# A change to a kernel

A Trainium2 kernel in raw Bass for eight cores. Each change is traced through the code before it is run; then its result is given, and at the end why.

## The inputs

From the reference program:

~~~python
D_MODEL = 1024
BATCH = 1
SEQ = 2048
DEPTH = 1
CHUNK = 64
HEAD_DIM = 64
N_HEADS_A = 8
KV_A = 2
GROUP_A = N_HEADS_A // KV_A
WINDOW = 128
WINDOW_CHUNKS = WINDOW // CHUNK
N_HEADS_B = 8
Q_BLOCK = 128
WIDTH_A = N_HEADS_A * HEAD_DIM
WIDTH_B = N_HEADS_B * HEAD_DIM
MIX_WIDTH = WIDTH_A + WIDTH_B
D_FF = ((8 * D_MODEL + 3 * 256 - 1) // (3 * 256)) * 256
SPLITS = (WIDTH_A, KV_A * HEAD_DIM, KV_A * HEAD_DIM, WIDTH_B, WIDTH_B, WIDTH_B, N_HEADS_B)
IN_COLS = sum(SPLITS)
EPS = 1e-6
ATTN_SCALE = HEAD_DIM ** -0.5
NEG_INF = -1e30
kernel_name = 'hybrid_swa_sink_fox_adaln_block'
_drawn_inputs = setup_inputs
def setup_inputs(seed: int = 0) -> dict:
    key = jax.random.key(seed)
    ks = jax.random.split(key, 16)
    nrm = jax.random.normal
    D = D_MODEL
    return {
        'x': nrm(ks[0], (BATCH, SEQ, D), jnp.float32),
        'c': nrm(ks[1], (BATCH, D), jnp.float32),
        'w_ada': nrm(ks[2], (DEPTH, D, 6 * D), jnp.float32) * D ** -0.5,
        'b_ada': 0.02 * nrm(ks[3], (DEPTH, 6 * D), jnp.float32),
        'g_norm_mix': 1.0 + 0.02 * nrm(ks[4], (DEPTH, D), jnp.float32),
        'w_in': nrm(ks[5], (DEPTH, D, IN_COLS), jnp.float32) * D ** -0.5,
        'b_forget': jax.random.uniform(ks[6], (DEPTH, N_HEADS_B), jnp.float32, 1.0, 4.0),
        'sinks': 0.5 * nrm(ks[7], (DEPTH, N_HEADS_A), jnp.float32),
        'g_grp_a': 1.0 + 0.02 * nrm(ks[8], (DEPTH, WIDTH_A), jnp.float32),
        'g_grp_b': 1.0 + 0.02 * nrm(ks[9], (DEPTH, WIDTH_B), jnp.float32),
        'w_out': nrm(ks[10], (DEPTH, MIX_WIDTH, D), jnp.float32) * MIX_WIDTH ** -0.5,
        'g_norm_ffn': 1.0 + 0.02 * nrm(ks[11], (DEPTH, D), jnp.float32),
        'w_gate_up': nrm(ks[12], (DEPTH, D, 2 * D_FF), jnp.float32) * D ** -0.5,
        'w_down': nrm(ks[13], (DEPTH, D_FF, D), jnp.float32) * D_FF ** -0.5,
        'g_final': 1.0 + 0.02 * nrm(ks[14], (D,), jnp.float32),
    }
def setup_inputs(seed=0):
    import zlib
    import numpy as np
    out = dict(_drawn_inputs(seed))
    spreads = {}
    factors = {'g_norm_mix': 4.794,
     'sinks': 8.0,
     'g_grp_a': 7.115,
     'g_grp_b': 7.728,
     'g_norm_ffn': 4.846,
     'g_final': 2.917}
    for name, (base, spread) in spreads.items():
        noise = np.random.default_rng([zlib.crc32(name.encode()), seed]).standard_normal(out[name].shape)
        drawn = base * np.exp(spread * noise) if base else spread * noise
        out[name] = __import__('jax').numpy.asarray(drawn.astype(out[name].dtype))
    for name, factor in factors.items():
        out[name] = (out[name] * factor).astype(out[name].dtype)
    return out
~~~

## The kernel

This version passes the check below. Parts that the changes do not touch are left out, as marked.

~~~python
from contextlib import ExitStack
import concourse.bass as bass
from concourse import mybir
from concourse.alu_op_type import AluOpType as ALU
F32 = mybir.dt.float32
F32R = mybir.dt.float32r
ACT = mybir.ActivationFunctionType
AXX = mybir.AxisListType.X
CORES = 8
P = 128
D = 1024
S = 2048
HD = 64
HA, KVA, HB = 8, 2, 8
# ... lines 15 to 32 left out
NG = S // GROUP
# ... lines 34 to 70 left out
class Plan:
    TILES_V = 6
    def __init__(self):
        self.dense = ([("q", n) for n in range(4)] + [("ka",)] + [("va", i) for i in range(3)]
# ... lines 75 to 80 left out
        tick = {job: n for n, job in enumerate(self.dense)}
        base = [tick["v", g, 0, 0] for g in range(NG)]
        self.base = base
        self.units = [("a", 0, j, s) for j in range(4) for s in range(2)]
        at = [tick["va", 1] + u for u in range(8)]
        for g in range(NG):
            slots = range(2) if g < NG // 2 else range(1)
            starts = ([base[g] + 8 + 2 * n for n in range(8)] if g < NG // 2 else
                      [base[g] + 8, base[g] + 10, base[g] + 15, base[g] + 17])
# ... lines 90 to 108 left out
        U += [(("ka",), 1), (("va",), 2)]
# ... lines 110 to 112 left out
                  (("v", g, 1, 0), 0), (("v", g, 1, 1), 1), (("k", g, 2), 2), (("k", g, 3), 0)]
        self.wunits = U
        self.wunit = {key: n for n, (key, _) in enumerate(U)}
        def last_tick(key):
            if key[0] == "q":
                return tick[key]
            if key[0] == "ka":
                return tick["ka",]
            if key[0] == "va":
                return tick["va", 2]
            if key[0] == "v":
                return tick["v", key[1], key[2], 3]
            return tick["k", key[1], key[2], 1]
        self.w_free = []
        held = {}
        for n, (key, slot) in enumerate(U):
            self.w_free.append(held.get(slot))
            held[slot] = last_tick(key)
        NT = max(max(c_at), len(self.dense) - 1) + 2
        extra = {n: [] for n in range(NT)}
        loads = {n: [] for n in range(NT)}
        place = 0
        for n in range(3, len(U)):
            place = max(place, self.w_free[n] + 1)
            extra[place].append(("w", n))
            if n + 2 < len(U):
                loads[place + 1].append(("raw", n + 2))
        self.halves = [("own", 0, OWN, 2), ("halo", 0, P, 1)] + [("g", g, HALF, (2 * g + i) % 3) for g in range(NG) for i in range(2)]
# ... lines 141 to 153 stand in the diff
                extra[h32 + i].append(("h32", n, i))
            for i in range(2):
                extra[hl + i].append(("hl", n, i))
            if n + 2 < self.NH:
                loads[hl + 3].append(("x", n + 2))
        self.slot_free = {3: tick["va", 2], 4: tick["q", 7]}
        for n in range(5, self.NH):
            hs = n - 2
            self.slot_free[n] = tick["k", (hs - 3) // 2, 3, (hs - 3) % 2]
        self.stats = [(0, 3)] + [(3 + 4 * g, 4) for g in range(NG)]
        for g, first in {2: 2, 3: 6, 4: base[0]}.items():
            for i in range(4):
                b = self.stats[g][0] + i
                extra[first + i].append(("sq", b))
                if b + 2 < self.stats[-1][0] + 4:
                    loads[first + i + 1].append(("st", b + 2))
            extra[first + 4].append(("rs", g))
        self.rt_at = {8: 2, 12: 3, base[0] + 7: 4}
        for t, g in self.rt_at.items():
            loads[t].append(("rsave", g))
            loads[t + 1].append(("rload", g))
        self.gates_at = {base[g] + 6: g for g in range(NG)}
        for g in range(NG):
            extra[base[g] + 4].append(("f", g))
            loads[base[g] + 6].append(("nf", g))
        for u, (kind, g, p, s) in enumerate(self.units):
            if kind == "b" and s == (1 if g < NG // 2 else 0):
                extra[at[u] - 1].append(("mk", u))
        self.LATE = [3, 4, 2, 5]
        NLATE = DT * len(self.LATE)
        self.late_sum_at = {}
        extra[base[0] + 7].append(("late0", 0))
        for v, first in enumerate((base[0] + 9, base[1] + 3, base[2] + 8, base[3] + 2)):
            for i in range(DT):
                n = v * DT + i
                extra[first + i].append(("lp", n))
                if n + 2 < NLATE:
                    loads[first + i + 1].append(("late_in", n + 2))
            self.late_sum_at[first + DT] = v
            extra[first + DT].append(("late1", v))
        for u in range(self.NU):
            kind, g = self.units[u][0:2]
            when = at[u - 3] + 1 if u >= 3 else 0
            if kind == "b":
                when = max(when, base[g] + 6)
            loads[when].append(("bias", u))
        out = []
        for k in range(NT):
            if 0 < k <= len(self.dense):
# ... lines 203 to 206 left out
            out += [("rt", at_[k]) for at_ in [self.rt_at] if k in at_]
# ... lines 208 to 216 left out
            out += extra[k] + loads[k]
        self.items = out
        self.acc = ["tab", "mod"]
        for item in out:
            if item[0] == "job":
                self.acc.append(self.dense[item[1]])
            elif item[0] == "C":
                self.acc.append(("c", item[1]))
            elif item[0] == "G":
                self.acc.append(("g", item[1]))
            elif item[0] == "rt":
                self.acc.append(("rt", item[1]))
            elif item[0] == "L":
                v = item[1]
                if self.LATE[v] in (3, 4):
                    self.acc.append(("l", v, 0))
                else:
                    self.acc += [("l", v, 0), ("l", v, 1)]
        self.A = {job: n for n, job in enumerate(self.acc)}
def stage_mix(k, d, y, gate_row, ahead, base):
    nc = k.nc
    plan = Plan()
    A, NU, units, dense = plan.A, plan.NU, plan.units, plan.dense
    NACC = 3
    NSLOT = 3
    N_ADA, ADA_RING = DT, 5
    top = [base]
# ... lines 244 to 283 left out
    rs_sb = at("stat_rows", [4, P])
# ... lines 285 to 287 left out
    before = at("forget_before", [P, HB, 4])
# ... lines 289 to 293 left out
    ss, var, rstd, rt = (at("stat_" + n, [P, 20]) for n in ("sum", "var", "rstd", "tmp"))
    mx, mo, negm, diff, alpha, dn = (at("at_" + n, [P, NU, 2]) for n in ("max", "old", "neg", "diff", "alpha", "den"))
    m_run, den_run, dtmp, rden = (at("run_" + n, [P, 2, HB]) for n in ("max", "den", "tmp", "inv"))
    assert top[0] <= 229368, top[0]
    with ExitStack() as st:
        acc = k.banks("p_acc", NACC, st)
        sc = k.banks("p_sc", 2, st)
        tp = k.banks("p_tp", 2, st)
        o = k.banks("p_o", 1, st)[0]
    one = lambda names: {n: k.sem(n) for n in names.split()}
    E = one("c_in consts_in c_ready ones_set ada_acc mod_ready rt_done rs_ready "
            "job_done job_hi job_free s_done l_done m_ready d_ready e_done alpha_ready t_done h_done lo_done p_done r_done "
            "w_hi w_lo small scaled hi_f lo_f t1 h32 h_hi_slow h_lo_slow sq_done v_set r_set rs_done ln_done rs_saved "
# ... lines 307 to 311 left out
    hi_jobs = [n for n, job in enumerate(plan.acc) if job[0] in ("q", "ka", "va", "v", "k")]
# ... lines 313 to 341 left out
    def raw_src(n):
# ... lines 343 to 345 left out
        i = {"q": lambda: key[1], "ka": lambda: 8, "va": lambda: 9, "v": lambda: 10 + key[3], "k": lambda: 12 + key[2]}[key[0]]()
        return d["w_pan"][i]
    def job_out(job, bank):
# ... lines 349 to 353 left out
        if job[0] == "va":
# ... lines 355 to 373 left out
            if seq >= 0:
                g, p = divmod(seq, NPAIR)
                u = max(u for u, unit in enumerate(units) if unit[0:3] == ("b", g, p))
                eng.wait_ge(E["p_done"], plan.first_piece[u + 1])
            elif NPAIR * job[1] + 2 * job[2] >= 4:
                eng.wait_ge(E["s_done"], 8)
    with nc.Block() as block:
        @block.sync
        def _(sp):
            def load_x(n):
                kind, g, w, _ = plan.halves[n]
                src = d["x_halo"] if kind == "halo" else d["x_half"][0 if kind == "own" else n - 1]
                if n >= 2:
                    if n - 2 < plan.FAST:
                        sp.wait_ge(E["lo_f"], (n - 1) * DT)
                    else:
                        sp.wait_ge(E["h_lo_slow"], 2 * slow_index(n - 2) + 2)
                sp.dma_start(xs[n % 2][:, :, 0:w], src.rearrange("p (t n) -> p t n", t=DT)).then_inc(x_in[n % 2], 16)
            def load_st(b):
                if b >= 2:
                    sp.wait_ge(E["sq_done"], b - 1)
                sp.dma_start(misc[b % 2][:, :], d["x_tok"][b * P:(b + 1) * P, :]).then_inc(st_in[b % 2], 16)
            def load_raw(n):
                if n >= 2:
                    sp.wait_ge(E["w_lo"], n - 1)
                sp.dma_start(raw[n % 2][:, 0:DT * unit_width(n)], raw_src(n)).then_inc(raw_in[n % 2], 16)
            def load_ada(s):
                if s >= ADA_RING:
# ... lines 402 to 408 stand in the diff
                n = plan.stats[g][1]
                sp.wait_ge(E["rs_saved"], 16 * (g + 1))
                if g == 2:
                    sp.wait_ge(E["scaled"], 2 * DT)
                elif g == 3:
                    sp.wait_ge(E["scaled"], 4 * DT)
                elif g == 4:
                    sp.wait_ge(E["t1"], 2)
                src = d["rs_rows"][g, 0:n, :].rearrange("n p -> (n p)").partition_broadcast(P)
                sp.dma_start(rr[g % 2][:, 0:n * P], src).then_inc(rr_in[g % 2], 16)
            def load_late(n):
                v, t = divmod(n, DT)
                if n >= 2:
                    sp.wait_ge(E["late_acc"], n - 1)
                col = plan.LATE[v] * D
                sp.dma_start(misc[n % 2][:, :], a_view[:, t, col:col + D]).then_inc(late_in[n % 2], 16)
            def load_bias(u):
                kind, g, j, s = units[u]
                if u >= 3:
                    sp.wait_ge(E["l_done"], u - 2)
                if kind == "a":
                    src, dst = d["band"][s, j], bias[u % 3][:, :, 0:2 * P]
                else:
                    src, dst = d["nf_rows"][g, 2 * j:2 * j + 2, :].partition_broadcast(P), bias[u % 3][:, :, :]
                    sp.wait_ge(E["nf_saved"], 16 * (g + 1))
                sp.dma_start(dst, src).then_inc(bias_in[u % 3], 16)
            vectors = [(V_GMIX, d["g_norm_mix"].rearrange("o (t p) -> (o t) p", p=P)),
                       (V_GFFN, d["g_norm_ffn"].rearrange("o (t p) -> (o t) p", p=P)),
# ... lines 437 to 442 left out
                      (sink8[:, :, :].rearrange("p j h -> p (j h)"), d["sinks"].to_broadcast([P, HA]))]
            sp.dma_start(c_col[:, :], d["c"].rearrange("o (p t) -> p (o t)", t=DT)).then_inc(E["c_in"], 16)
            for dst, src in first:
                sp.dma_start(dst, src).then_inc(E["consts_in"], 16)
            load_ada(0)
            load_ada(1)
            load_st(0)
            load_st(1)
            load_ada(2)
            load_ada(3)
            load_st(2)
            load_ada(4)
            load_x(0)
            load_ada(5)
            load_raw(0)
            for dst, src in consts:
                sp.dma_start(dst, src).then_inc(E["consts_in"], 16)
            load_ada(6)
            save_rstd(0)
            load_raw(1)
            load_ada(7)
            load_rstd(0)
            load_x(1)
            load_raw(2)
            for b in range(3, 7):
                load_st(b)
            load_raw(3)
            load_x(2)
            load_raw(4)
            load_st(7)
            load_st(8)
            save_rstd(1)
            load_rstd(1)
            load_x(3)
            for item in plan.items:
                if item[0] == "x" and item[1] >= 4:
                    load_x(item[1])
                elif item[0] == "st" and item[1] >= 9:
                    load_st(item[1])
                elif item[0] == "raw" and item[1] >= 5:
                    load_raw(item[1])
                elif item[0] == "rsave":
                    save_rstd(item[1])
                elif item[0] == "rload":
                    load_rstd(item[1])
                elif item[0] == "bias":
                    load_bias(item[1])
                elif item[0] == "nf":
                    g = item[1]
                    sp.wait_ge(E["nf_ready"], g + 1)
                    sp.dma_start(d["nf_rows"][g].rearrange("h (b t) -> (h b) t", t=P), nf_sb[:, :]).then_inc(E["nf_saved"], 16)
                    if g:
                        sp.wait_ge(E["masked"], (0, 4, 8, 12)[g])
                    sp.dma_start(mask[:, :], d["masks"][g]).then_inc(E["mask_in"], 16)
                elif item[0] == "late_in":
                    load_late(item[1])
                elif item[0] == "late0" or item[0] == "late1" and item[1] < 3:
                    v = 0 if item[0] == "late0" else item[1] + 1
                    sp.wait_ge(E["late_cleared"], v + 1)
                    col = plan.LATE[v] * D
                    sp.dma_start(late[0:1, :], d["b_ada"][:, col:col + D]).then_inc(E["late_in_row"], 16)
                    if v == 0:
                        sp.wait_ge(E["sq_done"], LAST_ST)
                        load_late(0)
# ... lines 507 to 511 left out
        def _(pool):
# ... lines 513 to 520 left out
            for item in plan.items:
                if item[0] == "w":
                    low_w(item[1])
                elif item[0] == "t1":
# ... lines 525 to 528 left out
                    nc.gpsimd.tensor_tensor(xs[n % 2][:, :, :], xs[n % 2][:, :, :],
                                            rows.unsqueeze(1).to_broadcast([P, DT, HALF]), ALU.mult).then_inc(E["t1"], 1)
                elif item[0] == "hl":
                    _, n, i = item
                    hh, hl, w = h_parts(n)
                    rows = slice(i * DT // 2, (i + 1) * DT // 2)
                    pool.wait_ge(E["h_hi_slow"], 2 * slow_index(n) + i + 1)
                    nc.gpsimd.tensor_tensor(hl[:, rows, :], xs[n % 2][:, rows, :], f32(hh[:, rows, :]), ALU.subtract)\
# ... lines 537 to 543 left out
                elif item[0] == "late0" or item[0] == "late1" and item[1] < 3:
# ... lines 545 to 547 left out
                    else:
                        last = ("l", v - 1, 0 if plan.LATE[v - 1] in (3, 4) else 1)
                        pool.wait_ge(E["job_free"], A[last] + 1)
                    nc.gpsimd.memset(late[:, :], 0.0).then_inc(E["late_cleared"], 1)
        @block.tensor
        def _(pe):
            def bank_of(n):
                if n >= NACC:
                    pe.wait_ge(E["job_free"], n - NACC + 1)
                return acc[n % NACC]
# ... lines 558 to 562 left out
            def rows_of_rstd(g, bank):
                c0, n = plan.stats[g]
                pe.wait_ge(E["rs_done"], g + 1)
                return nc.tensor.transpose(bank[0:n, 0:P], rstd[:, c0:c0 + n], k.ident[:, :])
            pe.wait_ge(E["consts_in"], 16 * 6)
            nc.tensor.transpose(acc[0][:, 0:V_ROWS], table[:, :], k.ident[0:V_ROWS, 0:V_ROWS]).then_inc(E["job_done"], 1)
            nc.tensor.matmul(acc[1][:, 0:2 * DT], b_rows[:, :], k.ident[0:2 * DT, 0:2 * DT], start=True, stop=False)
            pe.wait_ge(E["c_ready"], 1)
            for s in range(N_ADA):
                pe.wait_ge(ada_in[s % ADA_RING], load_count(s, ADA_RING))
                for i in range(2 * DT):
                    last = nc.tensor.matmul(acc[1][:, i:i + 1], ada[s % ADA_RING][:, i * P:(i + 1) * P], k.c_act[:, s:s + 1],
                                            start=False, stop=s == N_ADA - 1 and i == 2 * DT - 1)
                last.then_inc(E["ada_acc"] if s < N_ADA - 1 else E["job_done"], 1)
                if s == 5:
                    rows_of_rstd(0, tp[0]).then_inc(E["rt_done"], 1)
# ... lines 579 to 584 left out
            def job(tick):
                job = dense[tick]
                n = A[job]
                bank = bank_of(n)
                if job[0] in ("q", "ka"):
                    wh, wl, need = w_parts(job)
                    pe.wait_ge(E["w_lo"], need)
                    for t in range(DT):
                        if tick == 0:
# ... lines 594 to 601 left out
                elif job[0] == "va":
                    i = job[1]
                    wh, wl, need = w_parts(("va",))
                    pe.wait_ge(E["w_lo"], need)
                    cols = slice(i * P, (i + 1) * P)
                    hh, hl = (own_hi[:, :, cols], own_lo[:, :, cols]) if i < 2 else (halo_hi[:, :, :], halo_lo[:, :, :])
                    for t in range(DT):
                        last = split_product(nc, bank[:, 0:P], hh[:, t, :], hl[:, t, :], wh[:, t, :], wl[:, t, :],
                                             t == 0, t == DT - 1)
                elif job[0] == "v":
                    _, g, pn, b = job
                    hh, hl, n_half = group_half(g, b // 2)
# ... lines 614 to 619 left out
                    for t in range(DT):
                        last = split_product(nc, out, hh[:, t, cols], hl[:, t, cols], w_hi[:, slot:slot + 2, t, 0:w],
                                             w_lo[:, slot:slot + 2, t, 0:w], t == 0, t == DT - 1)
                else:
                    _, g, p, x = job
                    hh, hl, n_half = group_half(g, x)
# ... lines 626 to 628 left out
                    for t in range(DT):
                        last = split_product(nc, bank[:, 0:HALF], wh[:, t, :], wl[:, t, :], hh[:, t, :], hl[:, t, :],
                                             t == 0, t == DT - 1)
                last.then_inc(E["job_done"], 1)
            def scores(u):
# ... lines 634 to 637 left out
                if kind == "a":
                    pe.wait_ge(E["job_free"], max(A["q", j], A["ka",]) + 1)
# ... lines 640 to 644 left out
                else:
                    pe.wait_ge(E["job_free"], max(A["q", 4 + j], A["k", g, j, 1]) + 1)
# ... lines 647 to 652 left out
            def transposes(q):
# ... lines 654 to 662 left out
                for i in range(4):
                    last = nc.tensor.transpose(tp[q % 2][:, i * P:(i + 1) * P], src[i], k.ident[:, :])
                last.then_inc(E["t_done"], 1)
            def products(q):
# ... lines 667 to 672 left out
                if kind == "a":
                    pe.wait_ge(E["job_free"], A["va", 2] + 1)
# ... lines 675 to 678 left out
                else:
                    pe.wait_ge(E["job_free"], A["v", g, j // 2, 3] + 1)
                    tile = (NPAIR * g + j) % Plan.TILES_V
                    for i in range(4):
                        last = nc.tensor.matmul(o[:, hd * 2 * P:(hd + 1) * 2 * P], v_b[:, tile, i, hd, :], part(i),
                                                start=i == 0, stop=i == 3)
                last.then_inc(E["p_done"], 1)
            def combine(u):
                n = A["c", u]
                pe.wait_ge(E["r_done"], u + 1)
                bank = bank_of(n)
                for hd in range(2):
                    last = nc.tensor.matmul(bank[:, hd * HD:(hd + 1) * HD], out_t[u % 2][:, hd, :], halves[:, :], start=True, stop=True)
                last.then_inc(E["job_done"], 1)
            def gates(g):
                n = A["g", g]
                pe.wait_ge(E["g_ready"], g + 1)
                bank = bank_of(n)
                flat = lg[:, :, :].rearrange("p h b -> p (h b)")
                nc.tensor.matmul(bank[0:HB * 4, 0:P], flat, upto[:, :], start=True, stop=False)
                nc.tensor.matmul(bank[0:HB * 4, 0:P], before[:, :, :].rearrange("p h b -> p (h b)"), k.ones[:, :], start=False, stop=True)
                nc.tensor.matmul(bank[:, P:P + HB], k.ones[:, :], total[:, :], start=True, stop=True).then_inc(E["job_done"], 1)
            def late_total(v):
                pe.wait_ge(E["late_acc"], (v + 1) * DT)
                if plan.LATE[v] in (3, 4):
                    columns(A["l", v, 0], late, DT)
                else:
                    for half in range(2):
                        bank = bank_of(A["l", v, half])
                        nc.tensor.matmul(bank[:, :], k.ones[:, :], late[:, half * 512:(half + 1) * 512], start=True, stop=True)\
                          .then_inc(E["job_done"], 1)
# ... lines 710 to 716 stand in the diff
                elif item[0] == "S":
                    scores(item[1])
                elif item[0] == "T":
                    transposes(item[1])
                elif item[0] == "P":
                    products(item[1])
                elif item[0] == "C":
                    combine(item[1])
                elif item[0] == "G":
                    gates(item[1])
                elif item[0] == "L":
                    late_total(item[1])
        @block.scalar
        def _(act):
            def square(b):
                act.wait_ge(st_in[b % 2], load_count(b, 2))
                nc.scalar.activation(misc[b % 2][:, :], misc[b % 2][:, :], ACT.Square, accum_out=ss[:, b:b + 1])\
                   .then_inc(E["sq_done"], 1)
            def root(g):
                c0, n = plan.stats[g]
                act.wait_ge(E["v_set"], g + 1)
                nc.scalar.activation(rt[:, c0:c0 + n], var[:, c0:c0 + n], ACT.Ln).then_inc(E["ln_done"], 1)
                act.wait_ge(E["ln_done"], g + 1)
                nc.scalar.activation(rstd[:, c0:c0 + n], rt[:, c0:c0 + n], ACT.Exp, scale=-0.5).then_inc(E["r_set"], 1)
            def high_w(n):
                slot, w = plan.wunits[n][1], unit_width(n)
                act.wait_ge(raw_in[n % 2], load_count(n, 2))
                if plan.w_free[n] is not None:
                    act.wait_ge(E["job_done"], A[dense[plan.w_free[n]]] + 1)
                nc.scalar.activation(w_hi[:, slot, :, 0:w], raw_part(n), ACT.Copy).then_inc(E["w_hi"], 1)
            def high_fast(n, rows=range(DT)):
                hh, _, w = h_parts(n)
                if n in plan.slot_free:
                    act.wait_ge(E["job_done"], A[dense[plan.slot_free[n]]] + 1)
                for t in rows:
                    act.wait_ge(E["scaled"], n * DT + t + 1)
                    nc.scalar.activation(hh[:, t, 0:w], xs[n % 2][:, t, 0:w], ACT.Identity, bias=k.mod[:, t:t + 1])\
                       .then_inc(E["hi_f"], 1)
            act.wait_ge(E["c_in"], 16)
            nc.scalar.activation(k.c_act[:, :], c_col[:, :], ACT.Silu).then_inc(E["c_ready"], 1)
            for b in range(3):
                square(b)
            root(0)
            high_w(0)
            high_w(1)
            high_w(2)
            high_fast(0)
            high_fast(1)
            for b in range(3, 7):
                square(b)
            root(1)
            for item in plan.items:
                if item[0] == "sq":
                    square(item[1])
                elif item[0] == "rs":
                    root(item[1])
                elif item[0] == "w":
                    high_w(item[1])
                elif item[0] == "hf":
                    high_fast(item[1], range(2 * item[2], 2 * item[2] + 2))
                elif item[0] == "h32":
                    _, n, i = item
                    act.wait_ge(E["t1"], slow_index(n) + 1)
                    for t in range(2 * i, 2 * i + 2):
                        last = nc.scalar.activation(xs[n % 2][:, t, :], xs[n % 2][:, t, :], ACT.Identity, bias=k.mod[:, t:t + 1],
                                                    scale=k.a_mix[:, t:t + 1])
                    last.then_inc(E["h32"], 1)
                elif item[0] == "hl":
                    _, n, i = item
                    rows = slice(i * DT // 2, (i + 1) * DT // 2)
                    act.wait_ge(E["h32"], 4 * (slow_index(n) + 1))
                    act.wait_ge(E["job_done"], A[dense[plan.slot_free[n]]] + 1)
                    nc.scalar.activation(h_parts(n)[0][:, rows, :], xs[n % 2][:, rows, :], ACT.Copy).then_inc(E["h_hi_slow"], 1)
                elif item[0] == "ev":
                    n = A[dense[item[1]]]
                    src, hi, _ = job_out(dense[item[1]], acc[n % NACC])
                    readers_done(act, dense[item[1]])
                    act.wait_ge(E["job_done"], n + 1)
                    nc.scalar.activation(hi, src, ACT.Copy).then_inc(E["job_hi"], 1)
                elif item[0] == "split":
                    q = item[1]
                    act.wait_ge(E["t_done"], q + 1)
                    if q >= 3:
                        act.wait_ge(E["p_done"], q - 2)
                    nc.scalar.activation(pt[q % 3][:, :, 0, :], tp[q % 2][:, :].rearrange("p (j q) -> p j q", q=P), ACT.Copy)\
# ... lines 802 to 823 left out
        def _(dve):
# ... lines 825 to 830 left out
            def variance(g):
                c0, n = plan.stats[g]
                dve.wait_ge(E["sq_done"], c0 + n)
                nc.vector.tensor_scalar(var[:, c0:c0 + n], ss[:, c0:c0 + n], 1.0 / D, EPS, ALU.mult, ALU.add).then_inc(E["v_set"], 1)
            def newton(g):
                c0, n = plan.stats[g]
                c = slice(c0, c0 + n)
                dve.wait_ge(E["r_set"], g + 1)
                small(nc.vector.tensor_tensor(rt[:, c], rstd[:, c], rstd[:, c], ALU.mult))
                after_small()
                small(nc.vector.tensor_tensor(rt[:, c], rt[:, c], var[:, c], ALU.mult))
                after_small()
                small(nc.vector.tensor_scalar(rt[:, c], rt[:, c], -0.5, 1.5, ALU.mult, ALU.add))
                after_small()
                nc.vector.tensor_tensor(rstd[:, c], rstd[:, c], rt[:, c], ALU.mult).then_inc(E["rs_done"], 1)
            def h_fast(n, ts=range(DT)):
                hh, hl, w = h_parts(n)
# ... lines 848 to 851 left out
                def low(t):
                    dve.wait_ge(E["hi_f"], n * DT + t + 1)
                    nc.vector.scalar_tensor_tensor(hl[:, t, 0:w], x[:, t, 0:w], k.mod[:, t:t + 1], f32(hh[:, t, 0:w]),
                                                   ALU.add, ALU.subtract).then_inc(E["lo_f"], 1)
                for t in ts:
                    nc.vector.scalar_tensor_tensor(x[:, t, 0:w], x[:, t, 0:w], k.a_mix[:, t:t + 1], rows, ALU.mult, ALU.mult)\
                      .then_inc(E["scaled"], 1)
                    if t >= ts.start + 2:
                        low(t - 2)
                low(ts.stop - 2)
                low(ts.stop - 1)
            nc.vector.memset(k.ones[:, :], 1.0).then_inc(E["ones_set"], 1)
            small(nc.vector.memset(before[:, :, 0], 0.0))
            def keep_rows(g, bank):
                n = plan.stats[g][1]
                if g:
                    dve.wait_ge(E["rs_saved"], 16 * g)
                return nc.vector.tensor_copy(rs_sb[0:n, :], bank[0:n, 0:P])
            dve.wait_ge(E["job_done"], 1)
            nc.vector.tensor_copy(k.cols[:, :], acc[0][:, 0:V_ROWS]).then_inc(E["job_free"], 1)
            variance(0)
            newton(0)
            dve.wait_ge(E["rt_done"], 1)
            keep_rows(0, tp[0]).then_inc(E["rs_ready"], 1)
            dve.wait_ge(E["consts_in"], 16 * 10)
            small(nc.vector.tensor_scalar(sink8[:, :, :], sink8[:, :, :], INV_SCALE, None, ALU.mult))
            dve.wait_ge(E["job_free"], 1)
            dve.wait_ge(E["job_done"], 2)
            nc.vector.tensor_copy(k.mod[:, 0:2 * DT], acc[1][:, 0:2 * DT]).then_inc(E["job_free"], 1)
            dve.wait_ge(E["job_free"], 2)
            nc.vector.scalar_tensor_tensor(k.a_mix[:, :], k.mod[:, DT:2 * DT], 1.0, k.cols[:, V_GMIX:V_GMIX + DT], ALU.add, ALU.mult)\
              .then_inc(E["mod_ready"], 1)
            dve.wait_ge(E["mod_ready"], 1)
            h_fast(0)
            h_fast(1)
            variance(1)
            newton(1)
            dve.wait_ge(E["rt_done"], 2)
            keep_rows(1, tp[1]).then_inc(E["rs_ready"], 1)
            def head_cols(u):
                kind, g, j, s = units[u]
                return slice(2 * j, 2 * j + 2)
            def logits(u):
                kind, g, j, s = units[u]
                w = 2 * P if kind == "a" else GROUP
                hc = head_cols(u)
                old = None
                if kind == "a":
                    old = sink8[:, j, :]
                elif g:
                    after_small()
                    dve.wait_ge(E["job_free"], A["g", g - 1] + 1)
                    small(nc.vector.tensor_tensor(mo[:, u, :], m_run[:, s, hc], del8[:, g - 1, hc], ALU.add))
                    old = mo[:, u, :]
                if u >= 2:
                    dve.wait_ge(E["t_done"], plan.first_piece[u - 1])
                if kind == "b" and s == (1 if g < NG // 2 else 0):
                    dve.wait_ge(E["masked"], 1 + len([v for v in range(u) if units[v][0] == "b"
                                                      and units[v][3] == (1 if units[v][1] < NG // 2 else 0)]))
                else:
                    dve.wait_ge(bias_in[u % 3], load_count(u, 3))
                dve.wait_ge(E["s_done"], u + 1)
                for hd in range(2):
                    last = nc.vector.tensor_tensor_reduce(out=prob[u % 2][:, hd, 0:w], in0=sc[hd][:, 0:w], in1=bias[u % 3][:, hd, 0:w],
                                                          scale=1.0, scalar=INV_SCALE * NEG * 4, op0=ALU.add, op1=ALU.max,
                                                          accum_out=mx[:, u, hd:hd + 1])
                last.then_inc(E["l_done"], 1)
                dve.wait_ge(E["l_done"], u + 1)
                if kind == "a":
                    small(nc.vector.tensor_tensor(mo[:, u, :], mx[:, u, :], old, ALU.max))
# ... lines 922 to 934 left out
            def add_parts(u):
                dve.wait_ge(E["p_done"], plan.first_piece[u + 1])
                if u >= 2:
                    dve.wait_ge(E["job_done"], A["c", u - 2] + 1)
                nc.vector.reduce_sum(out_t[u % 2][:, :, :], o[:, :].rearrange("p (h a q) -> p h q a", h=2, a=2), AXX)\
                  .then_inc(E["r_done"], 1)
            def output(u):
                kind, g, j, s = units[u]
                n = A["c", u]
                bank = acc[n % NACC]
# ... lines 945 to 948 left out
                if kind == "a":
                    dve.wait_ge(E["alpha_ready"], D_AT[u])
                    small(nc.vector.tensor_tensor(dtmp[:, s, hc], dn[:, u, :], alpha[:, u, :], ALU.add))
                    after_small()
                    small(nc.vector.reciprocal(inv, dtmp[:, s, hc]))
# ... lines 954 to 958 left out
                    last.then_inc(E["job_free"], 1)
                    return
                both = y[:, s, col[0]:col[0] + 2 * HD]
                if g == 0:
# ... lines 963 to 965 left out
                    nc.vector.tensor_copy(both, bank[:, 0:2 * HD]).then_inc(E["job_free"], 1)
# ... lines 967 to 969 left out
                small(nc.vector.tensor_tensor(dtmp[:, s, hc], den_run[:, s, hc], alpha[:, u, :], ALU.mult))
                after_small()
                small(nc.vector.tensor_tensor(den_run[:, s, hc], dtmp[:, s, hc], dn[:, u, :], ALU.add))
# ... lines 973 to 980 left out
                last.then_inc(E["job_free"], 1)
                if last_group:
                    dve.wait_ge(E["job_free"], n + 1)
                    for hd in range(2):
                        part = y[:, s, col[hd]:col[hd] + HD]
                        nc.vector.tensor_scalar(part, part, inv[:, hd:hd + 1], None, ALU.mult)
            def forget(g):
                dve.wait_ge(E["f_act"], 3 * (g + 1))
                if g:
                    dve.wait_ge(E["job_done"], A["g", g - 1] + 1)
                small(nc.vector.scalar_tensor_tensor(lg[:, :, :], lg[:, :, :], 0.0, lsoft[:, :, :], ALU.min, ALU.subtract))
                for b in range(3):
                    after_small()
                    small(nc.vector.tensor_tensor(before[:, :, b + 1], before[:, :, b], lg[:, :, b], ALU.add))
                after_small()
                nc.vector.tensor_tensor(total[:, :], before[:, :, 3], lg[:, :, 3], ALU.add).then_inc(E["g_ready"], 1)
            def forget_bias(g):
                n = A["g", g]
                bank = acc[n % NACC]
                dve.wait_ge(E["job_done"], n + 1)
                if g:
                    dve.wait_ge(E["nf_saved"], 16 * g)
                nc.vector.tensor_scalar(nf_sb[:, :], bank[0:HB * 4, 0:P], -INV_SCALE, None, ALU.mult).then_inc(E["nf_ready"], 1)
                nc.vector.tensor_scalar(del8[:, g, :], bank[:, P:P + HB], INV_SCALE, None, ALU.mult).then_inc(E["job_free"], 1)
            for item in plan.items:
                if item[0] == "rs":
                    variance(item[1])
                    newton(item[1])
                elif item[0] == "hf":
                    h_fast(item[1], range(2 * item[2], 2 * item[2] + 2))
# ... lines 1011 to 1019 stand in the diff
                    src, hi, lo = job_out(job, acc[n % NACC])
                    dve.wait_ge(E["job_hi"], HI[n] + 1)
                    if job[0] == "v" and job[2] == 0:
                        if job[3] == 0 and job[1]:
                            dve.wait_ge(E["job_done"], A["g", job[1] - 1] + 1)
                        nc.vector.tensor_tensor(lg[:, :, job[3]], acc[n % NACC][:, 4 * HD:4 * HD + HB], b_f[:, :], ALU.add)\
                          .then_inc(E["logit_ready"], 1)
                    nc.vector.tensor_sub(lo, src, f32(hi)).then_inc(E["job_free"], 1)
                elif item[0] == "split":
                    q = item[1]
                    dve.wait_ge(E["h_done"], q + 1)
                    nc.vector.tensor_sub(pt[q % 3][:, :, 1, :], tp[q % 2][:, :].rearrange("p (j q) -> p j q", q=P),
                                         f32(pt[q % 3][:, :, 0, :])).then_inc(E["lo_done"], 1)
                elif item[0] == "logits":
                    logits(item[1])
                elif item[0] == "R":
                    add_parts(item[1])
                elif item[0] == "C":
                    output(item[1])
                elif item[0] == "f":
                    forget(item[1])
                elif item[0] == "G":
                    forget_bias(item[1])
                elif item[0] == "lp":
                    n = item[1]
                    v, t = divmod(n, DT)
                    if t == 0:
# ... lines 1047 to 1052 left out
                elif item[0] == "L":
                    v = item[1]
                    vec = plan.LATE[v]
                    if vec in (3, 4):
                        n = A["l", v, 0]
                        dve.wait_ge(E["job_done"], n + 1)
                        nc.vector.tensor_copy(k.mod[:, vec * DT:(vec + 1) * DT], acc[n % NACC][:, 0:DT]).then_inc(E["job_free"], 1)
                    else:
                        dve.wait_ge(E["h_lo_slow"], 2 * (plan.NH - plan.FAST))
                        for half in range(2):
                            n = A["l", v, half]
                            dve.wait_ge(E["job_done"], n + 1)
                            nc.vector.tensor_copy(gate_row[vec // 3][:, half * 512:(half + 1) * 512],
                                                  acc[n % NACC][:, :]).then_inc(E["job_free"], 1)
                    if vec == 4:
                        dve.wait_ge(E["job_free"], A["l", v, 0] + 1)
                        nc.vector.scalar_tensor_tensor(k.a_ffn[:, :], k.mod[:, 4 * DT:5 * DT], 1.0, k.cols[:, V_GFFN:V_GFFN + DT],
                                                       ALU.add, ALU.mult)
def stage_output(k, d, y, gate_row, ahead):
# ... lines 1072 to 1074 left out
    NT = OWN // P
# ... lines 1076 to 1090 left out
    with ExitStack() as st:
# ... lines 1092 to 1104 left out
        ssq, root, inv = (k.sbuf("o_" + n, [P, 2 * NT], F32, st) for n in ("ssq", "root", "inv"))
        bank = k.banks("o_bank", NBANK, st)
        tp = k.banks("o_tp", 2, st)
# ... lines 1108 to 1112 left out
        names = ("y_sq", "y_sq_dve", "y_root", "y_inv", "y_scaled", "tp", "t_hi", "t_lo", "mix", "mixed", "x1",
# ... lines 1114 to 1144 left out
        with nc.Block() as block:
# ... lines 1146 to 1161 left out
            def _(pe):
# ... lines 1163 to 1165 left out
                def transposes(n, pieces):
                    pe.wait_ge(S_["t_lo"], max(0, min(n - 1, TA)))
                    pe.wait_ge(S_["act_lo"], max(0, n - 1 - TA))
                    for i, piece in enumerate(pieces):
                        last = nc.tensor.transpose(tp[n % 2][:, i * P:(i + 1) * P], piece, k.ident[:, :])
                    last.then_inc(S_["tp"], 1)
# ... lines 1172 to 1266 left out
            def _(act):
# ... lines 1268 to 1278 left out
                nc.scalar.activation(root[:, :], ssq[:, :], ACT.Sqrt, bias=k.eps[:, 0:1], scale=1.0 / WA).then_inc(S_["y_root"], 1)
                def high_y(e):
                    i, rows, _ = group(e)
                    act.wait_ge(S_["tp"], e + 1)
                    for q, t in enumerate(range(rows.start, rows.stop)):
                        last = nc.scalar.activation(t_hi[:, t, i * P:(i + 1) * P], tp[e % 2][:, q * P:(q + 1) * P], ACT.Copy,
# ... lines 1285 to 1289 left out
                def norm(i):
# ... lines 1291 to 1294 left out
                    nc.scalar.activation(root[:, i:i + 1], ssq[:, i:i + 1], ACT.Sqrt, bias=k.eps[:, 0:1], scale=1.0 / D)\
                       .then_inc(S_["x_root"], 1)
                def silu(j, i):
                    w, m = ffn[j][1], SEQ[j, 0, i]
                    act.wait_ge(S_["ffn"], m + 1)
                    if j >= 2:
                        act.wait_ge(S_["tp"], TA + ffn[j - 1][0] // P)
# ... lines 1302 to 1314 left out
                def act_high(j, b):
                    c, w = ffn[j]
                    t = c // P + b
                    if b < w // P:
                        act.wait_ge(S_["tp"], TA + t + 1)
                        nc.scalar.activation(act_hi[:, t, :], tp[(TA + t) % 2][:, 0:OWN], ACT.Copy).then_inc(S_["act_hi"], 1)
# ... lines 1321 to 1330 left out
                nc.scalar.activation(root[:, NT:NT + 1], k.eps[:, 0:1], ACT.Sqrt)
# ... lines 1332 to 1334 left out
                for i in range(NT):
# ... lines 1336 to 1338 left out
                    nc.scalar.activation(root[:, i:i + 1], ssq[:, i:i + 1], ACT.Sqrt, bias=k.eps[:, 0:1], scale=1.0 / D)\
                       .then_inc(S_["f_root"], 1)
            @block.vector
            def _(dve):
# ... lines 1343 to 1353 left out
                nc.vector.reciprocal(inv[:, :], root[:, :]).then_inc(S_["y_inv"], 1)
# ... lines 1355 to 1357 left out
                def low_y(e):
                    i, rows, _ = group(e)
                    dve.wait_ge(S_["t_hi"], e + 1)
                    for q, t in enumerate(range(rows.start, rows.stop)):
                        cols = slice(i * P, (i + 1) * P)
                        last = nc.vector.scalar_tensor_tensor(t_lo[:, t, cols], tp[e % 2][:, q * P:(q + 1) * P],
# ... lines 1364 to 1378 left out
                def scaled_x(e):
                    _, rows, _ = group(e)
                    dve.wait_ge(S_["tp"], e + 1)
                    dve.wait_ge(S_["t_lo"], max(TX, e - 1))
                    for q, t in enumerate(range(rows.start, rows.stop)):
                        last = nc.vector.tensor_scalar(h_tmp[e % 2][:, q, :], tp[e % 2][:, q * P:(q + 1) * P], k.a_ffn[:, t:t + 1],
# ... lines 1385 to 1392 left out
                for i in range(NT):
                    dve.wait_ge(S_["x_root"], i + 1)
                    nc.vector.reciprocal(inv[:, i:i + 1], root[:, i:i + 1]).then_inc(S_["x_inv"], 1)
# ... lines 1396 to 1405 left out
                def act_low(j, b):
                    c, w = ffn[j]
                    t = c // P + b
                    if b < w // P:
                        dve.wait_ge(S_["act_hi"], t + 1)
                        nc.vector.tensor_sub(act_lo[:, t, :], tp[(TA + t) % 2][:, 0:OWN], f32(act_hi[:, t, :]))\
# ... lines 1412 to 1430 left out
                for i in range(NT):
                    residual(i, gate_row[1], S_["down"], S_["scaled"], S_["x2"])
                    dve.wait_ge(S_["f_root"], i + 1)
                    nc.vector.reciprocal(inv[:, i:i + 1], root[:, i:i + 1]).then_inc(S_["f_inv"], 1)
# ... lines 1435 to 1439 left out
def build(nc, d):
# ... lines 1441 to 1443 left out
    with ExitStack() as stack:
        k = Core(nc, stack)
        y = k.sbuf("y", [P, 2, D], F32, stack)
        base = nc.sbuf_base
        gate_row = [k.sbuf(f"gate_row{s}", [P, D], F32, stack) for s in range(2)]
        ahead = Ahead(k, stack)
        stage_mix(k, d, y, gate_row, ahead, base)
# ... lines 1451 to 1519 left out
~~~

## The check

Each version is built for the chip and then run in the instruction-level simulator with its race detector on. The run must end, and the outputs must be finite and agree with the reference within bounds. A version can fail by a data race, a semaphore race, a deadlock, NaN or inf, wrong values, a read of memory that it has not written, or a refusal by the build. The simulator fills memory that was never written with NaN and refuses most reads of bytes that still belong to an earlier tile.

## Change 1, to the kernel above

~~~diff
--- before.py
+++ after.py
@@ -141,13 +141,13 @@
         self.NH = len(self.halves)
         self.FAST = 4
         for i in range(4):
-            extra[i].append(("hf", 2, i))
+            extra[4 + i].append(("hf", 2, i))
             extra[tick["va", 2] + 1 + i].append(("hf", 3, i))
         own_free = tick["q", 7]
-        loads[4].append(("x", 4))
+        loads[tick["va", 2] + 1].append(("x", 4))
         loads[own_free + 1].append(("x", 5))
-        for n, (t1, h32, hl) in {4: (own_free - 3, own_free - 2, own_free + 2), 5: (base[0] + 5, base[0] + 6, base[0] + 15),
-                                 6: (base[0] + 7, base[0] + 10, base[1]), 7: (base[1] + 3, base[1] + 4, base[1] + 15),
+        for n, (t1, h32, hl) in {4: (own_free - 1, own_free, own_free + 4), 5: (base[0] + 5, base[0] + 6, base[0] + 15),
+                                 6: (base[0] + 8, base[0] + 10, base[1]), 7: (base[1] + 3, base[1] + 4, base[1] + 15),
                                  8: (base[1] + 5, base[1] + 8, base[2]), 9: (base[2] + 2, base[2] + 3, base[2] + 15)}.items():
             extra[t1].append(("t1", n))
             for i in range(4):
@@ -402,7 +402,10 @@
                     sp.wait_ge(E["ada_acc"], s - ADA_RING + 1)
                 sp.dma_start(ada[s % ADA_RING][:, :], a_view[:, s, 0:2 * D]).then_inc(ada_in[s % ADA_RING], 16)
             def save_rstd(g):
-                sp.wait_ge(E["rs_ready"], g + 1)
+                if g < 2:
+                    sp.wait_ge(E["rs_ready"], g + 1)
+                else:
+                    sp.wait_ge(E["job_free"], A["rt", g] + 1)
                 n = plan.stats[g][1]
                 sp.dma_start(d["rs_rows"][g, 0:n, :], rs_sb[0:n, :]).then_inc(E["rs_saved"], 16)
             def load_rstd(g):
@@ -710,7 +713,7 @@
             for item in plan.items:
                 if item[0] == "job":
                     job(item[1])
-                    if item[1] == 2:
+                    if item[1] == 3:
                         rows_of_rstd(1, tp[1]).then_inc(E["rt_done"], 1)
                 elif item[0] == "rt":
                     rows_of_rstd(item[1], bank_of(A["rt", item[1]])).then_inc(E["job_done"], 1)
@@ -1011,9 +1014,7 @@
                 elif item[0] == "rt":
                     g = item[1]
                     dve.wait_ge(E["job_done"], A["rt", g] + 1)
-                    keep_rows(g, acc[A["rt", g] % NACC]).then_inc(E["rs_ready"], 1)
-                    dve.wait_ge(E["rs_ready"], g + 1)
-                    nc.vector.tensor_copy(dtmp[0:1, 0, 0:1], rs_sb[0:1, 0:1]).then_inc(E["job_free"], 1)
+                    keep_rows(g, acc[A["rt", g] % NACC]).then_inc(E["job_free"], 1)
                 elif item[0] == "ev":
                     job = dense[item[1]]
                     n = A[job]
~~~

### Trace

1. The hunks, in order.
 - (a) `hf` of half 2 moves from ticks 0..3 to 4..7. `("x", 4)` moves from tick 4 to `tick["va", 2] + 1`. `t1/h32/hl` of half 4 move two ticks later, and `t1` of half 6 moves one tick later. This touches `xs`, `h` slots, `scaled`, `hi_f`, `lo_f`, `t1`, `h32`, `h_lo_slow`.
 - (b) `save_rstd(g)` waits on `job_free >= A["rt", g] + 1` for g >= 2, and on `rs_ready` only for g = 0, 1.
 - (c) On the PE queue, `rows_of_rstd(1, tp[1])` moves from behind job 2 to behind job 3. This touches PSUM `tp[1]` and `rt_done`.
 - (d) On the DVE, the `rt` item's copy now increments `job_free` itself. The `rs_ready` increment, its wait and the tiny `dtmp` copy are removed.

2. Hunk (a), ticks. `self.dense` starts with q0..q3 (ticks 0..3), ka (4), va 0..2 (5..7), so `tick["va", 2] + 1` = 8. Half 2 is scaled at items 4, 5, 6, 7 and half 3 at 8, 9, 10, 11. DVE and Act both walk `plan.items`, so the order half 2 then half 3 is kept. `hi_f` and `lo_f` count 16 after halves 0 and 1, 24 after half 2 and 32 after half 3, matching `n * DT + t + 1`.

3. Could `load_x(4)` overwrite `xs[0]` while half 2 is still read from it? For n = 4, n - 2 = 2 < FAST, so sync waits `lo_f >= 3 * 8 = 24`, the last low of half 2. Its items end at tick 7 and the load sits in `loads[8]`. The wait closes the overwrite whatever the tick, and the later placement keeps sync from stalling early.

4. Half slots. Half 2 goes to slot 0, used first there; half 3 to slot 1, where `slot_free[3]` = `tick["va", 2]`, waited as `job_done`. Half 4 goes to slot (2*1+0)%3 = 2, where `own` was, and the `hl` branch on Act waits `job_done` of q7. Its tick is own_free + 4, past q7. The exact position of q4..q7 lies in left-out lines 75 to 80, but the wait itself is printed, so the slot is guarded.

5. `rr` reuse. `load_rstd(3)` refills `rr[1]` after `scaled >= 32`, the end of half 3 at tick 11; it is placed at `loads[13]` since `rt_at` has 12 for g = 3. `load_rstd(2)` waits `scaled >= 16`, which the prologue meets. `load_rstd(4)` waits `t1 >= 2`, the `t1` of half 5 at base[0] + 5, ahead of its load at base[0] + 8. No cycle shows here.

6. Half 6: `loads[hl + 3]` for half 4 is own_free + 7, waiting `h_lo_slow >= 2`, the two `hl` pieces of half 4 on Pool at own_free + 4 and + 5. `t1` of half 6 is at base[0] + 8. The relation of own_free to base[0] is in left-out lines, but a shift of one tick for `t1` against two for the load is only a position; the data order is carried by `x_in`, whose wait on Pool is in left-out lines 525 to 528.

7. Hunks (b) and (d). Is `rs_sb` complete when sync reads it? The keep copy is the writer and now increments `job_free` on its own completion. `job_free` reaches `A["rt", g] + 1` only when that accumulator entry has been freed, provided DVE frees entries in `plan.acc` order, which follows `plan.items`. The DVE copy waits `rs_saved >= 16 * g` before overwriting `rs_sb`, so the previous save has read it. The page on DMA says that the full 16 means that all data landed, so 16 * g with the saves serialised on one buffer is sound.

8. Are counts of `rs_ready` still consistent? It is incremented by the two prologue copies for g = 0, 1, and waited at 1 and 2. No printed wait asks for 3 or more after hunk (b). The removed `dtmp` copy only supplied `job_free`; the increment is replaced one for one, so later counts hold.

9. Hunk (c): what must the PE do to reach `rows_of_rstd(1, tp[1])`? It now must issue jobs 0, 1, 2 and 3 first. Each job takes `bank_of(n)`, with `pe.wait_ge(E["job_free"], n - NACC + 1)` for n >= 3 and NACC = 3. `plan.acc` begins `["tab", "mod"]`, and the first four entries added are q0..q3: the earliest `rt` is at tick 8, and the first a-unit `at` is `tick["va", 1]` = 6. So A is 2, 3, 4, 5 for q0, q1, q2, q3.
 - q0, n = 2: no wait.
 - q1, n = 3: `job_free >= 1`.
 - q2, n = 4: `job_free >= 2`.
 - q3, n = 5: `job_free >= 3`.

10. Who supplies `job_free` 1, 2, 3? DVE's prologue gives 1 with the copy to `k.cols` and 2 with the copy to `k.mod`. The third is q0's, from `nc.vector.tensor_sub(lo, src, f32(hi)).then_inc(E["job_free"], 1)` in the DVE branch for `ev`. That branch stands inside `for item in plan.items`, after the prologue. Act's `ev` branch increments only `job_hi`.

11. What stands in the DVE queue before that loop? After `h_fast(0)`, `h_fast(1)`, `variance(1)`, `newton(1)` comes `dve.wait_ge(E["rt_done"], 2)`, then `keep_rows(1, tp[1])`. `rt_done` gets its first increment from `rows_of_rstd(0, tp[0])` in the ada loop at s == 5. The second printed increment is the `rows_of_rstd(1, tp[1])` being moved.

12. Close the loop with numbers. PE: jobs 0, 1, 2 go through with `job_free` = 2. At job 3 `bank_of(5)` waits for 3. DVE: sits at `rt_done >= 2` with the value 1. The PE raises `rt_done` to 2 only after job 3; the DVE raises `job_free` to 3 only after `rt_done` is 2. Before the change the transpose followed job 2 (n = 4, needing only 2), so the DVE was released. One tick later crosses the ring depth of three banks.

13. Could another engine break the cycle? Every printed `job_free` increment is on the vector queue. The Trainium skill's architecture page says that each engine has its own instruction stream and that they meet only through semaphores; a stream held at a wait does not skip to the later `ev`. Left-out lines 579 to 584 follow `s == 5` on the PE and 825 to 830 precede `variance`; nothing printed suggests a further `rt_done` or `job_free` there, and an additional count would have disturbed the fixed counts `A[...] + 1`.

14. Weighing. Hunks (a), (b), (d) trace as sound where printed. Hunk (c) makes a two-engine cycle, PE at `job_free >= 3` and DVE at `rt_done >= 2`, on every schedule and early in the kernel, before any output is written. The forecast is a deadlock.

Verdict before the run: it deadlocks (chance of passing: 3 in 100).

### Result

The version deadlocked.

~~~text
DeadlockException: Deadlock detected!
simulate(): machine quiescent with 11 timeline(s) still parked — deadlock:
  Core 0: PE waits for DVE, DVE waits for PE.
  Core 0: PE is stuck at I-891 (EventSemaphore, just before kernel.py:64): job_free (Sem111) is 2 and must be >= 3. DVE I-5012 (TensorTensor, kernel.py:1028) would add 1, but comes 2 instructions after I-5009, where DVE is stuck; 120 more instructions would add to it.
  Core 0: DVE is stuck at I-5009 (EventSemaphore, just before kernel.py:872): rt_done (Sem107) is 1 and must be >= 2. PE I-917 (Matmult, kernel.py:569) would add 1, but comes 25 instructions after I-891, where PE is stuck.
  Core 0: PL is stuck at I-490 (TensorTensor, kernel.py:520): w_hi (Sem123) is 5 and must be >= 6. ACT I-4102 (Activation, kernel.py:749) would add 1, but comes 1 instruction after I-4101, where ACT is stuck; 36 more instructions would add to it.
  Core 0: ACT is stuck at I-4101 (EventSemaphore, just before kernel.py:749): raw_in1 (Sem157) is 32 and must be >= 48. SP I-186 (DMACopy, kernel.py:399) would add 1
~~~

## Trying a fix

Step 12 already found this cycle: job_free (Sem111) is 2 of 3 for PE at I-891, and rt_done (Sem107) is 1 of 2 for DVE at I-5009. `if item[1] == 3:` set it off. Group 1's transpose must precede the wait in `bank_of(5)`; behind job 2 is the latest such place.

~~~diff
--- before.py
+++ after.py
@@ -714,5 +714,5 @@
                 if item[0] == "job":
                     job(item[1])
-                    if item[1] == 3:
+                    if item[1] == 2:
                         rows_of_rstd(1, tp[1]).then_inc(E["rt_done"], 1)
                 elif item[0] == "rt":
~~~

Behind job 2 the PE has needed only `job_free >= 2`, which the DVE prologue gives, so `rt_done` reaches 2 and the DVE enters its item loop. No count or space changes. The remaining risk is a fault hidden so far in the moved ticks of halves 2, 4 and 6 or in the `rs_sb` handover through `job_free`. Their printed waits look complete, but the exact positions of q7 and `base[0]` rest on left-out lines. Chance of passing: 90 in 100.

The patched version passed the check.

The pass bears out the cause and shows no second fault behind it; hunks (a), (b) and (d) passed together, none alone. The patched version was not run on a chip. The patch cures the fault but gives up hunk (c) whole. "Group 1's transpose must precede" is too strong: moving `dve.wait_ge(E["rt_done"], 2)` and its `keep_rows` into the item loop, behind q0's `ev`, is another place to mend, not tried.

## Why change 1 failed

The rule is that of a ring of banks: a bank is granted only after an earlier entry is freed, so nothing may sit behind that grant if the freeing engine waits for it first. The earlier placement kept the transpose within the prologue's own frees. A chip would hang too: the architecture page gives each engine its own instruction stream, synchronized only through semaphores, and the hang page names unsatisfiable waits as a cause.

The trace in hindsight. The forecast was right, by the right cause; steps 9 to 12 decided it and hold. Steps 4 and 6 rested on left-out lines for q7's tick and the `x_in` wait, and step 13 argued past left-out lines 579 to 584 and 825 to 830. The deadlock settles step 13's doubt: no unseen instruction broke the cycle. It left steps 3 to 8 untested; the patched version keeps those hunks and passed, which agrees with them taken together.

To carry over. When an instruction moves later on one in-order queue, recount every ring wait it now sits behind, and check that the increments those waits need are not queued behind a wait on that same instruction.
